# A change to a kernel

A Trainium2 kernel in raw Bass. Each change is traced through the code before it is run; then its result is given, and at the end why.

## The inputs

From the reference program:

~~~python
D_MODEL = 1024
BATCH = 1
SEQ = 1024
DEPTH = 2
HEAD_DIM = 64
A_HEADS = 4
A_QK = 2 * HEAD_DIM
A_V = 2 * HEAD_DIM
A_WIDTH = A_HEADS * A_V
B_HEADS = 8
B_DIM = HEAD_DIM
B_WIDTH = B_HEADS * B_DIM
DILATED_BRANCHES = ((128, 1), (512, 4), (2048, 16))
ATTN_BLOCK = 128
EVEN_IN = 2 * A_HEADS * A_QK + A_WIDTH + 3 * B_WIDTH
C_HEADS = 4
C_DK = D_MODEL // 2 // C_HEADS
C_DV = D_MODEL // C_HEADS
C_GATE_RANK = 16
C_TAU = 16.0
C_CHUNK = 64
ODD_IN = 2 * C_HEADS * C_DK + 2 * C_HEADS * C_DV + C_GATE_RANK
FFN_HIDDEN = -(-8 * D_MODEL // (3 * 256)) * 256
N_EVEN = (DEPTH + 1) // 2
N_ODD = DEPTH // 2
EPS = 1e-6
kernel_name = "hybrid_diffattn_dilated_gla_block"
f32 = jnp.float32
_drawn_inputs = setup_inputs
def setup_inputs(seed: int = 0) -> dict:
    key = jax.random.key(seed)
    ks = jax.random.split(key, 20)
    def w(k, shape, fan_in, gain=1.0):
        return jax.random.normal(k, shape, f32) * (gain * fan_in ** -0.5)
    return {
        "x": jax.random.normal(ks[0], (BATCH, SEQ, D_MODEL), f32),
        "c": jax.random.normal(ks[1], (BATCH, D_MODEL), f32),
        "ada_w": w(ks[2], (DEPTH, D_MODEL, 6 * D_MODEL), D_MODEL, 0.5),
        "ada_b": 0.01 * jax.random.normal(ks[3], (DEPTH, 6 * D_MODEL), f32),
        "norm_g": 1.0 + 0.02 * jax.random.normal(ks[4], (DEPTH, 4, D_MODEL), f32),
        "ev_w_in": w(ks[5], (N_EVEN, D_MODEL, EVEN_IN), D_MODEL),
        "ev_lambda": 0.1 * jax.random.normal(ks[6], (N_EVEN, 4, HEAD_DIM), f32),
        "ev_subln_g": 1.0 + 0.02 * jax.random.normal(ks[7], (N_EVEN, A_V), f32),
        "ev_w_out": w(ks[8], (N_EVEN, A_WIDTH + B_WIDTH, D_MODEL), A_WIDTH + B_WIDTH),
        "od_w_in": w(ks[9], (N_ODD, D_MODEL, ODD_IN), D_MODEL),
        "od_w_g2": w(ks[10], (N_ODD, C_GATE_RANK, C_HEADS * C_DK), C_GATE_RANK),
        "od_b_g2": 0.1 * jax.random.normal(ks[11], (N_ODD, C_HEADS * C_DK), f32),
        "od_head_g": 1.0 + 0.02 * jax.random.normal(ks[12], (N_ODD, C_DV), f32),
        "od_w_out": w(ks[13], (N_ODD, C_HEADS * C_DV, D_MODEL), C_HEADS * C_DV),
        "ffn_w_gate": w(ks[14], (DEPTH, D_MODEL, FFN_HIDDEN), D_MODEL),
        "ffn_w_up": w(ks[15], (DEPTH, D_MODEL, FFN_HIDDEN), D_MODEL),
        "ffn_w_down": w(ks[16], (DEPTH, FFN_HIDDEN, D_MODEL), FFN_HIDDEN),
    }
def setup_inputs(seed=0):
    import zlib
    import numpy as np
    out = dict(_drawn_inputs(seed))
    spreads = {}
    factors = {}
    for name, (base, spread) in spreads.items():
        noise = np.random.default_rng([zlib.crc32(name.encode()), seed]).standard_normal(out[name].shape)
        drawn = base * np.exp(spread * noise) if base else spread * noise
        out[name] = __import__('jax').numpy.asarray(drawn.astype(out[name].dtype))
    for name, factor in factors.items():
        out[name] = (out[name] * factor).astype(out[name].dtype)
    return out
~~~

## The kernel

This version passes the check below. Parts that the changes do not touch are left out, as marked.

~~~python
from contextlib import ExitStack
import math
import numpy as np
import concourse.bass as bass
from concourse import mybir
D = 1024
S = 1024
P = 128
KB = D // P
HALF = S // 2
A_HEADS, B_HEADS, HEAD_DIM = 4, 8, 64
C_HEADS, C_DK, C_DV, C_RANK, C_TAU = 4, 128, 256, 16, 16.0
FFN = 2816
FB = FFN // P
# ... lines 15 to 23 left out
PACK_FFN = [PACK_OUT[0] + KB, PACK_OUT[1] + KB]
PACK_UNITS = PACK_FFN[1] + FFN_UNITS
USE_IN, USE_OUT, USE_FFN = [0, 0], [0, 0], [0, 0]
USE_OUT[0] = 2 * NIN[0]
USE_FFN[0] = USE_OUT[0] + 2 * KB
USE_IN[1] = USE_FFN[0] + 2 * FFN_UNITS
USE_OUT[1] = USE_IN[1] + 2 * NIN[1]
USE_FFN[1] = USE_OUT[1] + 2 * KB
PAIRS_IN, PAIRS_OUT = 12, KB // 2
T_IN = [0, 2 * PAIRS_IN + 2 * PAIRS_OUT + 2 * FB]
T_OUT = [T_IN[0] + 2 * PAIRS_IN, T_IN[1] + 2 * PAIRS_IN]
T_FFN = [T_OUT[0] + 2 * PAIRS_OUT, T_OUT[1] + 2 * PAIRS_OUT]
def trunk_kernel(nc, xT, cT, weights, ada_w, ada_bT, norm_gT, lam_p, subln_g, w_g2, b_g2, head_g,
                 identity, distance, causal_bias, dilated_bias, level_masks, outT):
    f32, f32r, u8 = mybir.dt.float32, mybir.dt.float32r, mybir.dt.uint8
    ALU, ACT, AX = mybir.AluOpType, mybir.ActivationFunctionType, mybir.AxisListType
    ctx = ExitStack()
    with ctx:
        def sb(name, shape, dt=f32):
            return ctx.enter_context(nc.sbuf_tensor(name, shape, dt))
        def sem(name):
            return ctx.enter_context(nc.semaphore(name))
        proj = nc.dram_tensor("proj", [24, P, S], f32, kind="Internal").ap()
        x = sb("x", [P, KB, S])
        h_hi = sb("h_hi", [P, KB, HALF], f32r)
        h_lo = sb("h_lo", [P, KB, HALF], f32r)
        w_raw = sb("w_raw", [P, 2, 1024])
        w_hi = sb("w_hi", [P, 2, 1024], f32r)
        w_lo = sb("w_lo", [P, 2, 1024], f32r)
        a_hi = sb("a_hi", [P, 2, HALF], f32r)
        a_lo = sb("a_lo", [P, 2, HALF], f32r)
        ybuf = sb("ybuf", [P, 8 * HALF])
        arena = sb("arena", [P, 20736])
        glr = sb("glr", [P, S])
        rinv = sb("rinv", [P, 3, HALF])
        ident = sb("ident", [P, P])
        mean_w = sb("mean_w", [P, P])
        ones = sb("ones", [P, P])
        masks = sb("masks", [P, 8, P], u8)
        wg2 = sb("wg2", [P, P])
        bg2 = sb("bg2", [P, 1])
        cs = sb("cs", [P, KB])
        ada_b = sb("ada_b", [P, 96])
        mod = sb("mod", [P, 96])
        ng = sb("ng", [P, 64])
        gain = sb("gain", [P, 64])
        small = sb("small", [P, 128])
# ... lines 71 to 82 stand in the diff
        q_dup = arena[:, 8192:10240].rearrange("p (c t) -> p c t", c=2)
        k_dup = arena[:, 10240:12288].rearrange("p (c t) -> p c t", c=2)
        hf, lf = (t[:, :, :].rearrange("p k t -> p (k t)") for t in (h_hi, h_lo))
        wf, wg = (t[:, :, :].rearrange("p k t -> p (k t)") for t in (w_hi, w_lo))
# ... lines 87 to 95 left out
        bias = arena[:, 18432:20480].rearrange("p (c k) -> p c k", c=2)
# ... lines 97 to 117 left out
        eps_c = small[:, 78:79]
        sub_g = small[:, 79:80]
# ... lines 120 to 126 stand in the diff
        free0, free1 = sem("bank0_free"), sem("bank1_free")
        exp_g = sem("exp_gate_done")
        st_done = sem("proj_stored")
        ah_done, al_done = sem("a_hi_done"), sem("a_lo_done")
        dn_done, dn_ev0, dn_ev1 = sem("down_done"), sem("down_read_act"), sem("down_read_dve")
        xn_done, hh_done, hl_done = sem("xn_done"), sem("h_hi_done"), sem("h_lo_done")
        sq_done, ssum_done, mean_done = sem("square_done"), sem("square_summed"), sem("mean_done")
        root_done, rinv_done, x_upd = sem("root_done"), sem("rinv_done"), sem("x_updated")
        ada_full = [sem("ada_full0"), sem("ada_full1")]
        ada_used, acc_done, ada_mm, mod_done = sem("ada_used"), sem("ada_summed"), sem("ada_mm"), sem("mod_done")
        cs_done, setup_done, lam_dot, lam_exp = sem("silu_c_done"), sem("setup_done"), sem("lam_dot"), sem("lam_exp")
        glr_mm, glr_done = sem("gate_rank_mm"), sem("gate_rank_done")
# ... lines 139 to 145 left out
        ta_done, ta_free = sem("turned_a"), sem("turned_a_read")
        td_done, td_free = sem("turned_d"), sem("turned_d_read")
# ... lines 148 to 153 left out
        g_vt, g_vtr, g_kt, g_ktr = sem("g_v_turned"), sem("g_v_copied"), sem("g_k_turned"), sem("g_k_copied")
        g_o, g_or, g_u, g_st = sem("g_out"), sem("g_out_read"), sem("g_update"), sem("g_state")
        g_root, g_on, g_silu, g_ot, g_yt = sem("g_root"), sem("g_normed"), sem("g_silu_r"), sem("g_out_turned"), sem("g_y")
        waited = sem("wait_carried")
        block = ctx.enter_context(nc.Block())
# ... lines 159 to 173 stand in the diff
            return USE_IN[layer] + half * NIN[layer]
        def ffn_base(layer, half):
            return USE_FFN[layer] + half * FFN_UNITS
        def dn_idx(layer, half):
            return 2 * layer + half
        LANE = [8, 14]
# ... lines 180 to 192 left out
        def _(sp):
            sp.sem_inc(st_done, 16)
            sp.dma_start(cs[:, :], cT).then_inc(s_const, 16)
            sp.dma_start(ada_b[:, :], ada_bT).then_inc(s_const, 16)
            sp.dma_start(ng[:, :], norm_gT).then_inc(s_const, 16)
            sp.dma_start(ident[:, :], identity).then_inc(s_const, 16)
# ... lines 199 to 210 stand in the diff
            def unit(pack, use, s):
                sp.wait_ge(lo_done, use + 1)
                src = weights[pack] if isinstance(pack, int) else weights[bass.ds(pack, 1)].rearrange("u p n -> (u p) n")
                sp.dma_start(w_raw[:, s, :], src).then_inc(raw_full[s], 16)
# ... lines 215 to 270 left out
            def gated():
# ... lines 272 to 274 left out
                with sp.Fori(0, C_HEADS) as h:
                    def row(i, n=1):
                        return proj[bass.ds(i, n)].rearrange("u p n -> p u n")
                    sp.wait_ge(g_yt, 4 * h + 1)
                    sp.dma_start(wg2[0:C_RANK, :], w_g2[bass.ds(h, 1)].rearrange("u p n -> (u p) n")).then_inc(g_w, 16)
                    sp.dma_start(bg2[:, :], b_g2[bass.ds(h, 1)].rearrange("u p n -> (u p) n")).then_inc(g_w, 16)
                    sp.dma_start(gq, proj[bass.ds(h, 1)].rearrange("u p n -> (u p) n")).then_inc(g_qk, 16)
                    sp.dma_start(gk, proj[bass.ds(4 + h, 1)].rearrange("u p n -> (u p) n")).then_inc(g_qk, 16)
# ... lines 283 to 290 stand in the diff
                if layer == 0:
                    attention()
# ... lines 293 to 296 left out
                for half in range(2):
                    use = ffn_base(layer, half)
# ... lines 299 to 330 left out
                    lo(2 * i + s, s)
        @block.tensor
# ... lines 333 to 353 stand in the diff
                if n:
# ... lines 355 to 367 stand in the diff
                before = (lambda t: LANE[0] * b + t) if kind == 0 else (lambda t: LANE[0] * 4 + LANE[1] * (b - 4) + t)
                def turn_v():
                    pe.wait_ge(v_full, 16 * b + 16)
                    for lane in range(2):
                        pe.wait_ge((ta_free, td_free)[lane], before(0) + 1)
# ... lines 373 to 425 left out
            def attention():
# ... lines 427 to 432 left out
                pe.wait_ge(ta_free, 4 * sum(LANE) + 1)
                pe.wait_ge(td_free, 4 * sum(LANE) + 1)
            def gated():
# ... lines 436 to 441 stand in the diff
                    for n in range(2):
                        mm = pe.matmul(bank(n), wg2[:, :], glr[:, n * 512:(n + 1) * 512], start=True, stop=True)
                    mm.then_inc(g_z, 1)
# ... lines 445 to 495 left out
                pe.wait_ge(g_yt, 4 * C_HEADS + 1)
            def down(layer, half):
                use, d = ffn_base(layer, half) + 2 * FB, dn_idx(layer, half)
                tiles = T_FFN[layer] + FB * (half + 1)
                pe.wait_ge(free0, tiles + 1)
# ... lines 501 to 511 stand in the diff
                with pe.Fori(1, FB // 2 - 1) as i:
                    for s in range(2):
                        row(i, s, False, False)
                row(FB // 2 - 1, 0, False, False)
                row(FB // 2 - 1, 1, False, True)
                pe.wait_ge(dn_ev0, 4 * (d + 1))
                pe.wait_ge(dn_ev1, 4 * (d + 1))
# ... lines 519 to 554 stand in the diff
                a.sem_inc(count, 1)
            def hi_at(base, i, s):
                slot = (base + s) % 2
# ... lines 558 to 609 stand in the diff
                    if last:
                        return
                    a.wait_ge(qk_full, 128 * b + 128)
                    c = n // 2
                    dst, src = ((q_split, q_dup), (k_high, k_dup))[n % 2]
# ... lines 615 to 663 left out
            def gated():
                with a.Fori(0, C_HEADS) as h:
# ... lines 666 to 698 left out
                    a.activation(ms, ms, ACT.Sqrt, bias=eps_c, scale=1.0 / C_DV).then_inc(g_root, 1)
                    a.wait_ge(g_r, 16 * h + 16)
                    a.activation(gvr[:, :, :], gvr[:, :, :], ACT.Silu).then_inc(g_silu, 1)
            a.wait_ge(s_const, 128)
            a.activation(cs[:, :], cs[:, :], ACT.Silu).then_inc(cs_done, 1)
# ... lines 704 to 785 stand in the diff
                    .then_inc(xn_done, 1)
# ... lines 787 to 810 stand in the diff
            def ada_acc_at(g):
                if isinstance(g, int):
                    return ada_acc[:, g, :]
# ... lines 814 to 827 left out
            def project(layer, half):
                base, tiles = in_base(layer, half), T_IN[layer] + PAIRS_IN * half
                st = PAIRS_IN * (2 * layer + half)
                ada0 = [[8, 20], [32, 44]][layer][half]
# ... lines 832 to 849 stand in the diff
                v.drain()
# ... lines 851 to 940 left out
            def gated():
# ... lines 942 to 945 left out
                with v.Fori(0, C_HEADS) as h:
# ... lines 947 to 1005 left out
                    for b in range(2):
                        for n in range(2):
                            v.wait_ge(g_ot, 4 * h + 2 * b + n + 1)
                            dst = yT[:, bass.ds(2 * h + b, 1), n * 512:(n + 1) * 512].rearrange("p u t -> p (u t)")
                            v.scalar_tensor_tensor(dst, bank(2 * b + n), hg[:, b:b + 1], gvr[:, b, n * 512:(n + 1) * 512],
                                                   ALU.mult, ALU.mult).then_inc(g_yt, 1)
            junk = arena[:, 20480:20608]
            v.memset(mean_w[:, :], 1.0 / D)
# ... lines 1014 to 1023 stand in the diff
            v.drain().then_inc(lam_dot, 1)
            v.wait_ge(lam_exp, 1)
            v.tensor_tensor(neglam, lam2[:, 1:2], lam2[:, 0:1], ALU.subtract)
# ... lines 1027 to 1046 stand in the diff
                else:
# ... lines 1048 to 1076 stand in the diff
                    for u in range(FB):
                        v.wait_ge(ah_done, FB * d + u + 1)
                        v.tensor_tensor(a_lo[:, u % 2, :], act[:, u, :], a_hi[:, u % 2, :].bitcast(f32), ALU.subtract)\
                            .then_inc(al_done, 1)
                        if ahead and u % 2 == 0 and u < 16:
                            xn(nl, nk, nh, u // 2)
                        if ahead and u % 2 and 3 < u < 20:
                            h_low(h_job(nl, nk, nh), (u - 5) // 2, y3[:, (u - 5) // 2, :])
# ... lines 1085 to 1094 stand in the diff
    from concourse.bass_utils import run_bass_kernel_spmd
    f = np.float32
    x, c, ada_w, ada_b, norm_g = (np.asarray(t) for t in (x, c, ada_w, ada_b, norm_g))
    ffn = [np.asarray(t) for t in (ffn_w_gate, ffn_w_up, ffn_w_down)]
# ... lines 1099 to 1103 left out
    for layer, (w_in, w_out) in enumerate(((ev_w_in, ev_w_out), (od_w_in, od_w_out))):
# ... lines 1105 to 1110 left out
        at = PACK_FFN[layer]
# ... lines 1112 to 1139 left out
    args = [nc.dram_tensor(k, a.shape, mybir.dt.from_np(a.dtype), kind="ExternalInput").ap() for k, a in arrays.items()]
# ... lines 1141 to 1144 left out
~~~

## The check

Each version is built for the chip and then run in the instruction-level simulator with its race detector on. The run must end, and the outputs must be finite and agree with the reference within bounds. A version can fail by a data race, a semaphore race, a deadlock, NaN or inf, wrong values, a read of memory that it has not written, or a refusal by the build. The simulator fills memory that was never written with NaN and refuses most reads of bytes that still belong to an earlier tile.

## Change 1, to the kernel above

~~~diff
--- before.py
+++ after.py
@@ -71,12 +71,15 @@
         ps = ctx.enter_context(nc.psum_tensor("ps", [P, 4096], f32))
         def bank(b, n=512):
             return ps[:, b * 512:b * 512 + n]
-        lamv = ybuf[:, 0:256]
         y3 = ybuf[:, :].rearrange("p (k t) -> p k t", k=KB)
         yT = arena[:, 0:8192].rearrange("p (k t) -> p k t", k=KB)
         act = arena[:, 0:FB * HALF].rearrange("p (k t) -> p k t", k=FB)
-        silu_g = arena[:, FB * HALF:FB * HALF + HALF]
+        exp_buf = [arena[:, 11264:11776], arena[:, 19968:20480]]
         sq = arena[:, 11776:15872].rearrange("p (k t) -> p k t", k=KB)
+        y_out1 = arena[:, 15872:19968].rearrange("p (k t) -> p k t", k=KB)
+        ada_first = arena[:, 0:16384].rearrange("p (g u n) -> p g u n", g=2, u=KB)
+        acc_first = arena[:, 16384:18432].rearrange("p (g n) -> p g n", g=2)
+        lamv, mask_f = arena[:, 18432:18688], arena[:, 18688:19712]
         stage = arena[:, 0:1024].rearrange("p (s t) -> p s t", s=2)
         ada_raw = arena[:, 1024:3072].rearrange("p (s n) -> p s n", s=2)
         ada_acc = arena[:, 3072:6144].rearrange("p (g n) -> p g n", g=3)
@@ -120,7 +123,8 @@
         hg = small[:, 80:82]
         eblast = small[:, 82:90]
         r1 = small[:, 90:92]
-        s_const, s_x = sem("consts_loaded"), sem("x_loaded")
+        s_const, s_x = sem("consts_loaded"), [sem("x_loaded0"), sem("x_loaded1")]
+        ada_big = [sem(f"ada_first{i}") for i in range(4)]
         raw_full = [sem("raw_full0"), sem("raw_full1")]
         hi_done, lo_done = sem("w_hi_done"), sem("w_lo_done")
         unit_used = sem("unit_used")
@@ -159,15 +163,23 @@
         def h_job(layer, kind, half):
             return 6 * layer + 2 * kind + half
         def stat_job(layer, kind, half):
-            order = {(0, 0): 0, (0, 1): 1, (1, 0): 2, (2, 0): 3, (1, 1): 4, (2, 1): 5,
-                     (3, 0): 6, (4, 0): 7, (3, 1): 8}
-            if (layer, kind, half) == (1, 0, 0):
-                return 7
-            if layer == 0:
-                return order[(kind, half)]
-            return 9 + {(0, 1): 0, (1, 0): 1, (2, 0): 2, (1, 1): 3, (2, 1): 4, (3, 0): 5, (3, 1): 6}[(kind, half)]
+            return {(0, 0): 7, (0, 1): 9, (1, 0): 10, (2, 0): 11, (1, 1): 12, (2, 1): 13, (3, 0): 14, (3, 1): 15}[(kind, half)] \
+                if layer else \
+                {(0, 0): 0, (0, 1): 1, (1, 0): 2, (2, 0): 3, (1, 1): 4, (2, 1): 5, (3, 0): 6, (3, 1): 8}[(kind, half)]
+        def hosted(layer, phase, half):
+            if phase == "in" and half == 0:
+                return (((0, 3, 1), y3) if layer else None), (layer, 0, 1)
+            if phase == "out" and half == 1:
+                return ((layer, 1, 0), y3), (layer, 2, 0)
+            if phase == "ffn" and half == 0:
+                return ((layer, 1, 1), y_out1), (layer, 2, 1)
+            if phase == "ffn" and half == 1:
+                return ((layer, 3, 0), y3), (None if layer else (1, 0, 0))
+            return None, None
         def rinv_slot(kind, half):
             return half if kind in (0, 2) else 2
+        def fill_job(layer, kind, half):
+            return 2 * (2 * layer + (kind == 2)) + half
         def upd(layer, kind, half):
             return 4 * layer + (0 if kind == 1 else 2) + half + 1
         def in_base(layer, half):
@@ -199,12 +211,16 @@
             sp.dma_start(lamv, lam_p).then_inc(s_const, 16)
             sp.dma_start(sub_g, subln_g).then_inc(s_const, 16)
             sp.dma_start(hg, head_g).then_inc(s_const, 16)
-            sp.dma_start(ybuf[:, 1024:2048], level_masks.rearrange("p l i -> p (l i)")).then_inc(s_const, 16)
-            for half in range(2):
-                sp.dma_start(x[:, :, half * HALF:(half + 1) * HALF],
-                             xT.rearrange("(k p) t -> p k t", p=P)[:, :, half * HALF:(half + 1) * HALF]).then_inc(s_x, 16)
+            sp.dma_start(mask_f, level_masks.rearrange("p l i -> p (l i)")).then_inc(s_const, 16)
+            x_in = xT.rearrange("(k p) t -> p k t", p=P)
+            sp.dma_start(x[:, :, 0:HALF], x_in[:, :, 0:HALF]).then_inc(s_x[0], 16)
+            for g in range(2):
+                for u in range(0, KB, 4):
+                    sp.dma_start(ada_first[:, g, u:u + 4, :], ada_w[KB * g + u:KB * g + u + 4].rearrange("u p n -> p u n"))\
+                        .then_inc(ada_big[2 * g + u // 4], 16)
+            sp.dma_start(x[:, :, HALF:S], x_in[:, :, HALF:S]).then_inc(s_x[1], 16)
             def ada_pair(pair):
-                sp.wait_ge(ada_used, 2 * pair + 1)
+                sp.wait_ge(ada_used, 2 * (pair - 8) + 1)
                 for s in range(2):
                     sp.dma_start(ada_raw[:, s, :], ada_w[bass.ds(2 * pair + s, 1)] .rearrange("u p n -> (u p) n")
                                  if not isinstance(pair, int) else ada_w[2 * pair + s]).then_inc(ada_full[s], 16)
@@ -283,8 +299,7 @@
                     sp.dma_start(gvr[:, :, :], row(8 + 2 * h, 2)).then_inc(g_v, 16)
                     sp.wait_ge(g_vt, 4 * h + 4)
                     sp.dma_start(gvr[:, :, :], row(16 + 2 * h, 2)).then_inc(g_r, 16)
-            with sp.Fori(0, 8) as pair:
-                ada_pair(pair)
+            sp.wait_ge(mod_done, 1)
             for layer in range(2):
                 for half in range(2):
                     project(layer, half)
@@ -333,21 +348,46 @@
         def _(pe):
             pe.sem_inc(unit_used, 2)
             pe.sem_inc(pv_done, 1)
-            def passes(out, wsl, mh, ml, first, last):
-                s, a, b = wsl
-                pe.matmul(out, w_hi[:, s, a:b], mh, start=first, stop=False)
-                pe.matmul(out, w_hi[:, s, a:b], ml, start=False, stop=False)
-                return pe.matmul(out, w_lo[:, s, a:b], mh, start=False, stop=last)
-            def unit(use, s, b):
+            def unit(use, s, b, job=None):
+                pe.wait_ge(hi_done, use + 1)
+                for k in range(KB):
+                    w = w_hi[:, s, k * P:(k + 1) * P]
+                    if job is not None:
+                        pe.wait_ge(hl_done, KB * job + k + 1)
+                    pe.matmul(bank(b), w, h_hi[:, k, :], start=k == 0, stop=False)
+                    pe.matmul(bank(b), w, h_lo[:, k, :], start=False, stop=False)
                 pe.wait_ge(lo_done, use + 3)
                 for k in range(KB):
-                    mm = passes(bank(b), (s, k * P, (k + 1) * P), h_hi[:, k, :], h_lo[:, k, :], k == 0, k == KB - 1)
+                    mm = pe.matmul(bank(b), w_lo[:, s, k * P:(k + 1) * P], h_hi[:, k, :], start=False, stop=k == KB - 1)
                 mm.then_inc(unit_used, 1)
-            def pairs(use, tiles, n):
-                with pe.Fori(0, n) as i:
+            def two_pairs(use, tiles, i, job):
+                for j in range(2):
                     for s in range(2):
-                        pe.wait_ge((free0, free1)[s], tiles + i + 1)
-                        unit(use + 2 * i + s, (use + s) % 2, s)
+                        pe.wait_ge((free0, free1)[s], tiles + 2 * i + j)
+                        unit(use + 4 * i + 2 * j + s, (use + s) % 2, 2 * j + s, job if j == s == 0 else None)
+            def pairs(layer, phase, half, use, tiles, n, job):
+                post, pre = hosted(layer, phase, half)
+                if phase == "out":
+                    for i in range(PAIRS_OUT):
+                        for s in range(2):
+                            pe.wait_ge((free0, free1)[s], tiles + i)
+                            unit(use + 2 * i + s, (use + s) % 2, 2 * (i % 2) + s, job if i == s == 0 else None)
+                            if post and (i, s) == (0, 1):
+                                mean(*post[0])
+                            if pre and (i, s) == (PAIRS_OUT - 1, 0):
+                                mean(*pre)
+                    return
+                two_pairs(use, tiles, 0, job)
+                if post:
+                    mean(*post[0])
+                at = 1
+                if pre:
+                    two_pairs(use, tiles, 1, None)
+                    two_pairs(use, tiles, 2, None)
+                    mean(*pre)
+                    at = 3
+                with pe.Fori(at, n // 2) as i:
+                    two_pairs(use, tiles, i, None)
             def mean(layer, kind, half):
                 n = stat_job(layer, kind, half)
                 pe.wait_ge(ssum_done, n + 1)
@@ -355,13 +395,13 @@
                     pe.wait_ge(root_done, n)
                 pe.matmul(bank(7), mean_w[:, :], rinv[:, rinv_slot(kind, half), :], start=True, stop=True)\
                     .then_inc(mean_done, 1)
-            def ada_turn(n, groups):
+            def ada_turn(n, groups, acc=ada_acc):
                 pe.wait_ge(acc_done, n + 1)
                 if n:
                     pe.wait_ge(mod_done, n)
                 for g in range(groups):
                     for m in range(KB):
-                        mm = pe.matmul(bank(6)[:, g * 8 + m:g * 8 + m + 1], ada_acc[:, g, m * P:(m + 1) * P],
+                        mm = pe.matmul(bank(6)[:, g * 8 + m:g * 8 + m + 1], acc[:, g, m * P:(m + 1) * P],
                                        ones[:, 0:1], start=True, stop=True)
                 mm.then_inc(ada_mm, 1)
             def attention_block(kind, b, slot):
@@ -436,6 +476,7 @@
                 pe.wait_ge(free0, T_OUT[1] + 1)
                 pe.wait_ge(free1, T_OUT[1] + 1)
                 pe.wait_ge(glr_done, 2)
+                pe.wait_ge(mod_done, 5)
                 with pe.Fori(0, C_HEADS) as h:
                     pe.wait_ge(g_w, 32 * h + 32)
                     pe.wait_ge(g_yt, 4 * h + 1)
@@ -501,11 +542,19 @@
                 pe.wait_ge(free1, tiles + 1)
                 pe.wait_ge(root_done, [[6, 8], [14, 15]][layer][half])
                 def row(i, s, first, last):
-                    pe.wait_ge(lo_done, use + 2 * i + s + 3)
+                    u = use + 2 * i + s
+                    slot = (use + s) % 2
+                    cols = [slice(m * P, (m + 1) * P) for m in range(KB)]
+                    pe.wait_ge(hi_done, u + 1)
+                    pe.wait_ge(ah_done, FB * d + 2 * i + s + 1)
+                    for m in range(KB):
+                        pe.matmul(bank(m), w_hi[:, slot, cols[m]], a_hi[:, s, :], start=first, stop=False)
                     pe.wait_ge(al_done, FB * d + 2 * i + s + 1)
-                    slot = (use + s) % 2
                     for m in range(KB):
-                        mm = passes(bank(m), (slot, m * P, (m + 1) * P), a_hi[:, s, :], a_lo[:, s, :], first, last)
+                        pe.matmul(bank(m), w_hi[:, slot, cols[m]], a_lo[:, s, :], start=False, stop=False)
+                    pe.wait_ge(lo_done, u + 3)
+                    for m in range(KB):
+                        mm = pe.matmul(bank(m), w_lo[:, slot, cols[m]], a_hi[:, s, :], start=False, stop=last)
                     mm.then_inc(unit_used, 1)
                 row(0, 0, True, False)
                 row(0, 1, False, False)
@@ -519,36 +568,29 @@
             pe.wait_ge(s_const, 128)
             pe.wait_ge(setup_done, 1)
             mean(0, 0, 0)
-            mean(0, 0, 1)
-            ada_turn(0, 2)
+            ada_turn(0, 2, acc_first)
             for layer in range(2):
-                if layer == 1:
-                    mean(1, 0, 1)
                 for half in range(2):
-                    pe.wait_ge(hl_done, 8 * (h_job(layer, 0, half) + 1))
                     use = in_base(layer, half)
-                    pairs(use, T_IN[layer] + PAIRS_IN * half, PAIRS_IN)
+                    pairs(layer, "in", half, use, T_IN[layer] + PAIRS_IN * half, PAIRS_IN, h_job(layer, 0, half))
                     if layer == 1:
-                        unit(use + 24, (use + 24) % 2, 2)
-                        pe.matmul(bank(3)[:, 0:1], ident[:, :], ones[:, 0:1], start=True, stop=True).then_inc(glr_mm, 1)
-                        pe.wait_ge(glr_done, half + 1)
+                        if half:
+                            pe.wait_ge(glr_done, 1)
+                        unit(use + 24, (use + 24) % 2, 5)
+                        pe.matmul(bank(4)[:, 0:1], ident[:, :], ones[:, 0:1], start=True, stop=True).then_inc(glr_mm, 1)
                     ada_turn(1 + 2 * layer + half, [[3, 3], [3, 1]][layer][half])
                 if layer == 0:
                     attention()
                 else:
                     gated()
                 for half in range(2):
-                    pe.wait_ge(hl_done, 8 * (h_job(layer, 1, half) + 1))
-                    pairs(USE_OUT[layer] + KB * half, T_OUT[layer] + PAIRS_OUT * half, PAIRS_OUT)
-                    mean(layer, 1, half)
-                    mean(layer, 2, half)
+                    pairs(layer, "out", half, USE_OUT[layer] + KB * half, T_OUT[layer] + PAIRS_OUT * half, PAIRS_OUT,
+                          h_job(layer, 1, half))
                 for half in range(2):
-                    pe.wait_ge(hl_done, 8 * (h_job(layer, 2, half) + 1))
-                    pairs(ffn_base(layer, half), T_FFN[layer] + FB * half, FB)
+                    pairs(layer, "ffn", half, ffn_base(layer, half), T_FFN[layer] + FB * half, FB,
+                          h_job(layer, 2, half))
                     down(layer, half)
-                    mean(layer, 3, half)
-                    if layer == 0 and half == 0:
-                        mean(1, 0, 0)
+            mean(1, 3, 1)
         @block.scalar
         def _(a):
             for count in (free0, exp_done, ta_free, g_or):
@@ -558,52 +600,81 @@
                 a.wait_ge(raw_full[slot], 16 * ((base + s) // 2 + i) + 16)
                 a.wait_ge(unit_used, base + 2 * i + s + 1)
                 a.activation(w_hi[:, slot, :], w_raw[:, slot, :], ACT.Copy).then_inc(hi_done, 1)
-            def square(layer, kind, half):
+            def square(layer, kind, half, src):
                 n = stat_job(layer, kind, half)
                 if kind in (0, 2):
                     if layer == 0 and kind == 0:
-                        a.wait_ge(s_x, 32)
+                        a.wait_ge(s_x[half], 16)
                     else:
                         a.wait_ge(x_upd, upd(layer - (kind == 0), 3 if kind == 0 else 1, half))
                     src = x[:, :, half * HALF:(half + 1) * HALF]
+                elif kind == 3:
+                    a.wait_ge(dn_ev1, 4 * (dn_idx(layer, half) + 1))
                 else:
-                    src = y3
-                    if kind == 3:
-                        a.wait_ge(dn_ev1, 4 * (dn_idx(layer, half) + 1))
-                    else:
-                        a.wait_ge(free1, T_OUT[layer] + PAIRS_OUT * (half + 1) + 1)
+                    a.wait_ge(free1, T_OUT[layer] + PAIRS_OUT * (half + 1) + 1)
+                if kind in (1, 3):
                     a.drain()
                 if n:
                     a.wait_ge(ssum_done, n)
-                a.activation(sq[:, :, :], src, ACT.Square).then_inc(sq_done, 1)
-                a.wait_ge(mean_done, n + 1)
-                r = rinv[:, rinv_slot(kind, half), :]
-                a.activation(r, bank(7), ACT.Sqrt, bias=eps_c).then_inc(root_done, 1)
-            def modulate(layer, kind, half, k, first_unit):
-                j = h_job(layer, kind, half)
+                dst = y3 if n == 0 else sq
+                a.activation(dst[:, 0:4, :], src[:, 0:4, :], ACT.Square)
+                a.activation(dst[:, 4:8, :], src[:, 4:8, :], ACT.Square).then_inc(sq_done, 1)
+            def root(layer, kind, half):
+                a.wait_ge(mean_done, stat_job(layer, kind, half) + 1)
+                a.activation(rinv[:, rinv_slot(kind, half), :], bank(7), ACT.Sqrt, bias=eps_c).then_inc(root_done, 1)
+            def modulate(layer, kind, half, k):
                 g = 8 * (4 * layer + (0 if kind == 0 else 2)) + k
                 sh = 48 * layer + (0 if kind == 0 else 24) + k
-                aj = 2 * (2 * layer + (kind == 2)) + half
-                a.wait_ge(xn_done, 8 * aj + k + 1)
+                a.wait_ge(xn_done, 8 * fill_job(layer, kind, half) + k + 1)
+                a.activation(y3[:, k, :], y3[:, k, :], ACT.Identity, bias=mod[:, sh:sh + 1], scale=gain[:, g:g + 1])
+            def write_h(k, src, first_unit):
                 if k == 0:
+                    a.drain()
                     a.wait_ge(unit_used, first_unit + 2)
-                a.activation(y3[:, k, :], y3[:, k, :], ACT.Identity, bias=mod[:, sh:sh + 1], scale=gain[:, g:g + 1])
-                a.drain()
-                a.activation(h_hi[:, k, :], y3[:, k, :], ACT.Copy).then_inc(hh_done, 1)
+                a.activation(h_hi[:, k, :], src, ACT.Copy).then_inc(hh_done, 1)
+            def hooks(layer, phase, half):
+                post, pre = hosted(layer, phase, half)
+                at = {}
+                def put(n, f, *args):
+                    at.setdefault(n, []).append((f, args))
+                if post:
+                    put(-1, square, *post[0], post[1])
+                    put(0 if phase == "out" else 1, root, *post[0])
+                if pre:
+                    put(1 if phase == "out" else 3, square, *pre, None)
+                    put(2.5 if phase == "out" else 5, root, *pre)
+                    for k in range(KB):
+                        if phase == "in":
+                            put(6 + k // 2, modulate, *pre, k)
+                        if phase == "out":
+                            put(2.5, modulate, *pre, k)
+                return at
+            def run(at, n):
+                for f, args in at.get(n, []):
+                    f(*args)
             def project(layer, half):
                 base = in_base(layer, half)
                 st = PAIRS_IN * (2 * layer + half)
-                with a.Fori(0, PAIRS_IN) as i:
+                at = hooks(layer, "in", half)
+                def pair(i, j):
                     for s in range(2):
                         hi_at(base, i, s)
                     a.wait_ge(unit_used, base + 2 * i + 3)
                     a.wait_ge(st_done, 16 * (st + i) + 16)
-                    a.activation(stage[:, 0, :], bank(0), ACT.Copy).then_inc(free0, 1)
+                    a.activation(stage[:, 0, :], bank(2 * j), ACT.Copy).then_inc(free0, 1)
+                run(at, -1)
+                if at:
+                    for i in range(PAIRS_IN):
+                        pair(i, i % 2)
+                        run(at, i)
+                else:
+                    with a.Fori(0, PAIRS_IN // 2) as i:
+                        for j in range(2):
+                            pair(2 * i + j, j)
                 if layer == 1:
                     hi_at(base + 24, 0, 0)
                     a.wait_ge(glr_mm, half + 1)
-                    a.activation(glr[:, half * HALF:(half + 1) * HALF], bank(2), ACT.Copy)\
-                        .then_inc(glr_done, 1)
+                    a.activation(glr[:, half * HALF:(half + 1) * HALF], bank(5), ACT.Copy).then_inc(glr_done, 1)
             def attention():
                 a.wait_ge(lam_dot, 2)
                 def split(b, slot, n, last=False):
@@ -704,82 +775,96 @@
             a.wait_ge(setup_done, 1)
             a.wait_ge(lam_dot, 1)
             a.activation(lam2, lam2, ACT.Exp).then_inc(lam_exp, 1)
-            square(0, 0, 0)
-            square(0, 0, 1)
+            square(0, 0, 0, None)
+            root(0, 0, 0)
             a.wait_ge(mod_done, 1)
             for k in range(KB):
-                modulate(0, 0, 0, k, 0)
+                modulate(0, 0, 0, k)
+                a.drain()
+                write_h(k, y3[:, k, :], 0)
             for layer in range(2):
-                if layer == 1:
-                    square(1, 0, 1)
                 project(layer, 0)
                 for k in range(KB):
-                    modulate(layer, 0, 1, k, in_base(layer, 1))
+                    write_h(k, y3[:, k, :], in_base(layer, 1))
                 project(layer, 1)
                 if layer == 0:
                     attention()
+                    a.wait_ge(ta_free, 4 * sum(LANE) + 1)
+                    a.wait_ge(td_free, 4 * sum(LANE) + 1)
                 else:
                     gated()
+                    a.wait_ge(g_yt, 4 * C_HEADS + 1)
                 for half in range(2):
                     base = USE_OUT[layer] + KB * half
-                    if layer == 0:
-                        a.wait_ge(ta_free, 4 * sum(LANE) + 1)
-                        a.wait_ge(td_free, 4 * sum(LANE) + 1)
-                    else:
-                        a.wait_ge(g_yt, 4 * C_HEADS + 1)
-                    a.wait_ge(unit_used, base + 2)
                     for k in range(KB):
-                        a.activation(h_hi[:, k, :], yT[:, k, half * HALF:(half + 1) * HALF], ACT.Copy).then_inc(hh_done, 1)
+                        write_h(k, yT[:, k, half * HALF:(half + 1) * HALF], base)
+                        if k in (3, 7) and not half:
+                            hi_at(base, 0, k // 4)
+                    at = hooks(layer, "out", half)
                     if half:
-                        a.wait_ge(x_upd, upd(layer, 1, 0))
+                        hi_at(base, 0, 0)
+                        hi_at(base, 0, 1)
+                    run(at, -1)
                     for i in range(PAIRS_OUT):
+                        for s in range(2):
+                            if i:
+                                hi_at(base, i, s)
+                        run(at, i - 0.5)
+                        a.wait_ge(unit_used, base + 2 * i + 3)
+                        a.activation((y3, y_out1)[half][:, 2 * i, :], bank(2 * (i % 2)), ACT.Copy).then_inc(free0, 1)
+                        run(at, i)
+                for k in range(KB):
+                    write_h(k, y3[:, k, :], ffn_base(layer, 0))
+                for half in range(2):
+                    base, tiles, d = ffn_base(layer, half), T_FFN[layer] + FB * half, dn_idx(layer, half)
+                    def pair(i, j):
                         for s in range(2):
                             hi_at(base, i, s)
                         a.wait_ge(unit_used, base + 2 * i + 3)
-                        a.activation(y3[:, 2 * i, :], bank(0), ACT.Copy).then_inc(free0, 1)
-                    square(layer, 1, half)
-                    square(layer, 2, half)
-                for k in range(KB):
-                    modulate(layer, 2, 0, k, ffn_base(layer, 0))
-                for half in range(2):
-                    base, tiles = ffn_base(layer, half), T_FFN[layer] + FB * half
-                    with a.Fori(0, FB) as i:
-                        for s in range(2):
-                            hi_at(base, i, s)
-                        a.wait_ge(unit_used, base + 2 * i + 3)
-                        a.wait_ge(free1, tiles + i + 1)
-                        a.activation(silu_g, bank(0), ACT.Exp, scale=-1.0).then_inc(exp_g, 1)
-                    d = dn_idx(layer, half)
+                        a.wait_ge(free1, tiles + i)
+                        a.activation(exp_buf[j], bank(2 * j), ACT.Exp, scale=-1.0).then_inc(exp_g, 1)
+                    at = hooks(layer, "ffn", half)
+                    run(at, -1)
+                    for i in range(6):
+                        pair(i, i % 2)
+                        run(at, i)
+                    with a.Fori(3, FB // 2) as i:
+                        for j in range(2):
+                            pair(2 * i + j, j)
                     base += 2 * FB
                     for u in range(FB):
                         hi_at(base, u // 2, u % 2)
                         if u == 0:
                             a.wait_ge(free1, tiles + FB + 1)
                         a.activation(a_hi[:, u % 2, :], act[:, u, :], ACT.Copy).then_inc(ah_done, 1)
-                        if u % 2 and 1 < u < 18 and (layer, half) != (1, 1):
+                        if (layer, half) != (1, 1):
                             nl, nk, nh = (layer, 2, 1) if half == 0 else (1, 0, 0)
-                            modulate(nl, nk, nh, (u - 3) // 2, ffn_base(layer, half) + 2 * FB)
+                            if u % 2 == 0 and u < 16:
+                                modulate(nl, nk, nh, u // 2)
+                            if u % 2 and 2 < u < 19:
+                                a.drain()
+                                write_h((u - 3) // 2, y3[:, (u - 3) // 2, :], base)
                     a.wait_ge(unit_used, base + FB + 2)
                     if (layer, half) != (1, 1):
-                        nl, nk, nh = (layer, 2, 1) if half == 0 else (1, 0, 0)
                         a.wait_ge(hl_done, 8 * (h_job(nl, nk, nh) + 1))
                     for m in range(0, KB, 2):
                         a.activation(y3[:, m, :], bank(m), ACT.Copy).then_inc(dn_ev0, 1)
-                    square(layer, 3, half)
-                    if layer == 0 and half == 0:
-                        square(1, 0, 0)
+            square(1, 3, 1, y3)
+            root(1, 3, 1)
         @block.vector
         def _(v):
             for count in (free1, s_read[0], s_read[1], td_free, o_done, v_read, blk_done, w_done, g_st, g_yt, g_pred,
                           ada_used):
                 v.sem_inc(count, 1)
-            def rsum(layer, kind, half):
+            def sum_squares(layer, kind, half):
                 n = stat_job(layer, kind, half)
                 r = rinv[:, rinv_slot(kind, half), :]
                 v.wait_ge(sq_done, n + 1)
-                v.tensor_reduce(r, sq.rearrange("p k t -> p t k"), axis=AX.X, op=ALU.add).then_inc(ssum_done, 1)
-                v.wait_ge(root_done, n + 1)
-                v.reciprocal(r, r).then_inc(rinv_done, 1)
+                v.tensor_reduce(r, (sq if n else y3).rearrange("p k t -> p t k"), axis=AX.X, op=ALU.add).then_inc(ssum_done, 1)
+            def inverse(layer, kind, half):
+                r = rinv[:, rinv_slot(kind, half), :]
+                v.wait_ge(root_done, stat_job(layer, kind, half) + 1)
+                v.reciprocal(r, r)
                 v.drain()
             def xn(layer, kind, half, k):
                 v.tensor_tensor(y3[:, k, :], x[:, k, half * HALF:(half + 1) * HALF], rinv[:, half, :], ALU.mult)\
@@ -787,24 +872,47 @@
             def h_low(job, k, src):
                 v.wait_ge(hh_done, 8 * job + k + 1)
                 v.tensor_tensor(h_lo[:, k, :], src, h_hi[:, k, :].bitcast(f32), ALU.subtract).then_inc(hl_done, 1)
-            def fill(layer, kind, half):
+            def normed(layer, kind, half):
                 for k in range(KB):
                     xn(layer, kind, half, k)
-                    if k:
-                        h_low(h_job(layer, kind, half), k - 1, y3[:, k - 1, :])
-                h_low(h_job(layer, kind, half), KB - 1, y3[:, KB - 1, :])
-            def update(layer, kind, half):
+            def low(layer, kind, half, src):
+                for k in range(KB):
+                    h_low(h_job(layer, kind, half), k, src[:, k, :])
+            def scaled(y):
+                v.tensor_tensor(y, y, bcast_k(rinv[:, 2, :]), ALU.mult)
+            def update(layer, kind, half, y):
                 g = 8 * (4 * layer + kind)
-                v.tensor_tensor(y3, y3, bcast_k(rinv[:, 2, :]), ALU.mult)
                 v.drain()
                 for k in range(KB):
                     xs = x[:, k, half * HALF:(half + 1) * HALF]
-                    op = v.scalar_tensor_tensor(xs, y3[:, k, :], gain[:, g + k:g + k + 1], xs, ALU.mult, ALU.add)
+                    v.scalar_tensor_tensor(xs, y[:, k, :], gain[:, g + k:g + k + 1], xs, ALU.mult, ALU.add)
                 v.drain().then_inc(x_upd, 1)
+            def hooks(layer, phase, half):
+                post, pre = hosted(layer, phase, half)
+                at = {}
+                def put(n, f, *args):
+                    at.setdefault(n, []).append((f, args))
+                out = phase == "out"
+                if post:
+                    put(-1, sum_squares, *post[0])
+                    put(0 if out else 1, inverse, *post[0])
+                    put(0 if out else 1, scaled, post[1])
+                    put(1 if out else 2, update, *post[0], post[1])
+                if pre:
+                    put(2 if out else 3, sum_squares, *pre)
+                    put(2 if out else 5, inverse, *pre)
+                    if phase == "in":
+                        put(6, normed, *pre)
+                    if out:
+                        put(2, normed, *pre)
+                return at
+            def run(at, n):
+                for f, args in at.get(n, []):
+                    f(*args)
             def bcast_k(row):
                 return row.rearrange("p (u t) -> p u t", u=1).broadcast_to([P, KB, HALF])
             def ada_unit(g, k, s, pair):
-                v.wait_ge(ada_full[s], 16 * pair + 16)
+                v.wait_ge(ada_full[s], 16 * (pair - 8) + 16)
                 v.scalar_tensor_tensor(ada_acc_at(g), ada_raw[:, s, :], cs[:, k:k + 1], ada_acc_at(g),
                                        ALU.mult, ALU.add).then_inc(ada_used, 1)
                 v.drain()
@@ -832,18 +940,29 @@
                 groups = [[3, 3], [3, 1]][layer][half]
                 v.memset(ada_acc[:, 0:groups, :], 0.0)
                 v.drain()
-                def tile(i):
+                def tile(i, j):
                     v.wait_ge(unit_used, base + 2 * i + 4)
                     v.wait_ge(st_done, 16 * (st + i) + 16)
-                    v.tensor_copy(stage[:, 1, :], bank(1)).then_inc(free1, 1)
-                with v.Fori(0, groups) as g:
+                    v.tensor_copy(stage[:, 1, :], bank(2 * j + 1)).then_inc(free1, 1)
+                at = hooks(layer, "in", half)
+                def group(g):
                     for j in range(4):
                         for s in range(2):
                             ada_unit(g, 2 * j + s, s, ada0 + 4 * g + j)
-                        tile(4 * g + j)
+                        tile(4 * g + j, j % 2)
+                        if at:
+                            run(at, 4 * g + j)
+                run(at, -1)
+                if at:
+                    for g in range(groups):
+                        group(g)
+                else:
+                    with v.Fori(0, groups) as g:
+                        group(g)
                 if groups < 3:
-                    with v.Fori(4 * groups, PAIRS_IN) as i:
-                        tile(i)
+                    with v.Fori(2 * groups, PAIRS_IN // 2) as i:
+                        for j in range(2):
+                            tile(2 * i + j, j)
                 columns(1 + 2 * layer + half, ada0 // 4, groups)
             def attention():
                 v.memset(slope[:, 0:1], 1.0)
@@ -1014,10 +1133,9 @@
             v.memset(ones[:, :], 1.0)
             v.memset(wg2[:, :], 0.0)
             v.memset(eps_c, EPS)
-            v.memset(ada_acc[:, :, :], 0.0)
             v.drain().then_inc(setup_done, 1)
             v.wait_ge(s_const, 128)
-            v.tensor_copy(masks.rearrange("p l i -> p (l i)"), ybuf[:, 1024:2048])
+            v.tensor_copy(masks.rearrange("p l i -> p (l i)"), mask_f)
             for i in range(2):
                 v.tensor_tensor_reduce(out=junk[:, 64 * i:64 * i + 64], in0=lamv[:, 128 * i:128 * i + 64], in1=lamv[:, 128 * i + 64:128 * i + 128],
                                        scale=1.0, scalar=0.0, op0=ALU.mult, op1=ALU.add, accum_out=lam2[:, i:i + 1])
@@ -1027,20 +1145,25 @@
             v.drain()
             v.tensor_scalar(neglam, neglam, -LAM_INIT, None, ALU.add)
             v.drain().then_inc(lam_dot, 1)
-            rsum(0, 0, 0)
-            rsum(0, 0, 1)
             v.wait_ge(cs_done, 1)
-            with v.Fori(0, 2) as g:
-                for j in range(4):
-                    for s in range(2):
-                        ada_unit(g, 2 * j + s, s, 4 * g + j)
+            for g in range(2):
+                for k in range(KB):
+                    v.wait_ge(ada_big[2 * g + k // 4], 16)
+                    if k == 0:
+                        v.tensor_scalar(acc_first[:, g, :], ada_first[:, g, k, :], cs[:, k:k + 1], None, ALU.mult)
+                    else:
+                        v.scalar_tensor_tensor(acc_first[:, g, :], ada_first[:, g, k, :], cs[:, k:k + 1], acc_first[:, g, :],
+                                               ALU.mult, ALU.add)
+                    v.drain()
+                if g == 0:
+                    sum_squares(0, 0, 0)
             columns(0, 0, 2)
-            fill(0, 0, 0)
+            inverse(0, 0, 0)
+            normed(0, 0, 0)
+            low(0, 0, 0, y3)
             for layer in range(2):
-                if layer == 1:
-                    rsum(1, 0, 1)
                 project(layer, 0)
-                fill(layer, 0, 1)
+                low(layer, 0, 1, y3)
                 project(layer, 1)
                 if layer == 0:
                     attention()
@@ -1048,29 +1171,36 @@
                     gated()
                 for half in range(2):
                     base = USE_OUT[layer] + KB * half
-                    for k in range(KB):
-                        h_low(h_job(layer, 1, half), k, yT[:, k, half * HALF:(half + 1) * HALF])
+                    low(layer, 1, half, yT[:, :, half * HALF:(half + 1) * HALF])
+                    at = hooks(layer, "out", half)
+                    run(at, -1)
                     for i in range(PAIRS_OUT):
                         v.wait_ge(unit_used, base + 2 * i + 4)
-                        v.tensor_copy(y3[:, 2 * i + 1, :], bank(1)).then_inc(free1, 1)
-                    rsum(layer, 1, half)
-                    update(layer, 1, half)
-                    rsum(layer, 2, half)
-                fill(layer, 2, 0)
+                        v.tensor_copy((y3, y_out1)[half][:, 2 * i + 1, :], bank(2 * (i % 2) + 1)).then_inc(free1, 1)
+                        run(at, i)
+                low(layer, 2, 0, y3)
                 for half in range(2):
-                    base, tiles = ffn_base(layer, half), T_FFN[layer] + FB * half
-                    with v.Fori(0, FB) as i:
-                        v.wait_ge(exp_g, FB * dn_idx(layer, half) + i + 1)
-                        v.tensor_scalar(silu_g, silu_g, 1.0, None, ALU.add)
+                    base, tiles, d = ffn_base(layer, half), T_FFN[layer] + FB * half, dn_idx(layer, half)
+                    def pair(i, j):
+                        e = exp_buf[j]
+                        v.wait_ge(exp_g, FB * d + i + 1)
+                        v.tensor_scalar(e, e, 1.0, None, ALU.add)
                         v.drain()
-                        v.reciprocal(silu_g, silu_g)
+                        v.reciprocal(e, e)
                         v.drain()
-                        v.tensor_tensor(silu_g, bank(0), silu_g, ALU.mult).then_inc(free0, 1)
+                        v.tensor_tensor(e, bank(2 * j), e, ALU.mult).then_inc(free0, 1)
                         v.drain()
                         v.wait_ge(unit_used, base + 2 * i + 4)
-                        v.tensor_tensor(act[:, bass.ds(i, 1), :].rearrange("p u t -> p (u t)"), silu_g, bank(1), ALU.mult)\
-                            .then_inc(free1, 1)
-                    d = dn_idx(layer, half)
+                        dst = act[:, i, :] if isinstance(i, int) else act[:, bass.ds(i, 1), :].rearrange("p u t -> p (u t)")
+                        v.tensor_tensor(dst, e, bank(2 * j + 1), ALU.mult).then_inc(free1, 1)
+                    at = hooks(layer, "ffn", half)
+                    run(at, -1)
+                    for i in range(6):
+                        pair(i, i % 2)
+                        run(at, i)
+                    with v.Fori(3, FB // 2) as i:
+                        for j in range(2):
+                            pair(2 * i + j, j)
                     base += 2 * FB
                     ahead = (layer, half) != (1, 1)
                     nl, nk, nh = (layer, 2, 1) if half == 0 else (1, 0, 0)
@@ -1085,10 +1215,10 @@
                     v.wait_ge(unit_used, base + FB + 2)
                     for m in range(1, KB, 2):
                         v.tensor_copy(y3[:, m, :], bank(m)).then_inc(dn_ev1, 1)
-                    rsum(layer, 3, half)
-                    update(layer, 3, half)
-                    if layer == 0 and half == 0:
-                        rsum(1, 0, 0)
+            sum_squares(1, 3, 1)
+            inverse(1, 3, 1)
+            scaled(y3)
+            update(1, 3, 1, y3)
 def kernel(x, c, ada_w, ada_b, norm_g, ev_w_in, ev_lambda, ev_subln_g, ev_w_out, od_w_in, od_w_g2, od_b_g2,
            od_head_g, od_w_out, ffn_w_gate, ffn_w_up, ffn_w_down):
     import concourse.bacc as bacc
~~~

### Trace

1. Hunks in order.
- Views: `lamv` and `mask_f` move to the arena. `silu_g` becomes two `exp_buf`. New are `y_out1`, `ada_first` and `acc_first`.
- Semaphores: `s_x` splits in two and `ada_big` has four.
- `stat_job` is rewritten with the same numbers. `hosted` and `fill_job` are new.
- SP: bulk `ada_first` loads, x in halves, ada pairs counted from 8, and `sp.wait_ge(mod_done, 1)`.
- PE: `unit` runs the hi passes before the lo pass. Pairs rotate over banks 0-3 and means are hosted inside phases. `ada_turn` takes `acc`, `gated` waits for `mod_done` 5, `row` is split in three, and the gate rank uses banks 4 and 5.
- ACT and DVE: `square`/`root` and `sum_squares`/`inverse`/`scaled`/`update` run as hooks, with double exp buffers.

2. Arena columns. `act` is 0:11264 (22*512), `exp_buf[0]` 11264:11776, `sq` 11776:15872, `y_out1` 15872:19968, `exp_buf[1]` 19968:20480. These are disjoint. At start, `ada_first` is 0:16384, `acc_first` 16384:18432, `lamv` 18432:18688, `mask_f` 18688:19712 and `junk` 20480:20608, also disjoint. No tensor is added, so SBUF does not grow.

3. Prelude. Eight constant DMAs give `s_const` 128, the value waited for. Each `ada_big` has one DMA and is waited at 16. Could job 1 of `sq`, `stage` or `ada_raw` overwrite `ada_first` while it is read? ACT and SP both wait for `mod_done` 1, which needs DVE's accumulation and PE's turn of `acc_first`; DVE's `ada_acc` memset is behind its own reads. Job 0 therefore squares into `y3`, which no constant load uses any more, and `sum_squares` reads `y3` under the same test. `xn` writes `y3` only after that sum and a drain. ACT waits `s_x[half]`, and DVE reads x only behind `sq_done`, so each half of x is ordered.

4. Ada counts. `ada_used` starts at 1. Pair 8 waits for 1, pair 9 for 3, and pair 47 for 79, which is 1 + 2*39. `ada_full[s]` is waited at 16*(pair-8)+16, one DMA per pair on each semaphore. Groups 3, 3, 3, 1 cover pairs 8 to 47, so ten groups follow the first two.

5. Bank rotation. Tile t uses banks 2*(t%2) and 2*(t%2)+1, and PE waits `tiles + t` on counters that start at 1. That means tiles through t-2 are released. At t=0 the phase before may still hold its last tile, which is odd because 12, 4 and 22 are even; that is bank 2 or 3, while tile 0 takes 0 or 1. At t=1 bank 2 or 3 is needed, and the wait `tiles + 1` covers that last tile. The loop ends agree: for n=22, `Fori(3, 11)` covers 6 to 21 (on PE in layer 1 ffn 1, `Fori(1, 11)` covers 2 to 21); for n=12, `Fori(1, 6)` or `Fori(3, 6)`. For DVE with one group, `Fori(2, 6)` gives tiles 4 to 11.

6. Exp buffers. ACT waits `free1 >= tiles + i`, so DVE has finished pair i-2 and its buffer is free. `exp_g` orders ACT's PSUM read before DVE's read of the same bank, and `free0` is raised by DVE after it. Each DVE instruction has one PSUM operand.

7. Job order. The hosted sequence is 0; in 0: 1; out 1: 2, 3; ffn 0: 4, 5; ffn 1: 6, 7; layer 1 in 0: 8, 9; out 1: 10, 11; ffn 0: 12, 13; ffn 1: 14; end: 15. `stat_job` returns exactly these. `down` waits `root_done` 6, 8, 14, 15 before overwriting bank 7, matching the jobs ahead of it. `x_upd` values run 1 to 8 in the order of `upd`, and `fill_job` counts 0 to 7 in execution order.

8. Does "out", half 1, deadlock? ACT squares job 2, DVE sums, PE runs units (0,0), (0,1), then the mean. ACT's root is after tile 0 and DVE's inverse after its tile 0. DVE updates after tile 1; ACT's square of job 3 waits for that `x_upd`. DVE sums after tile 2. PE needs unit (3,0) before the mean; ACT issues both `hi_at(base, 3, s)` before `run(at, 2.5)`. The second needs `unit_used` base+8, that is units 0 to 5 and the initial 2, and those need only tiles already drained. Then come root, inverse, `normed` and `modulate`. No cycle.

9. Does "ffn" or "in" stall? The post mean follows pairs 0 and 1, and ACT and DVE wait for it only after pair 1. The pre square at 3 needs the update at 2. The pre mean follows pairs 4 and 5, whose slots need tiles 2 and 3; the roots wait after pair 5. In "in", `normed` is at 6 on DVE after tile 6, and ACT's modulates begin after its pair 6 with the weights already split. Evacuations precede each hook, so a store does not hang on the mean. SP's inner project lines are left out.

10. `y3` and `y_out1`. Half 0 of "out" fills `y3`, half 1 `y_out1`, so `normed(layer, 2, 0)` may reuse `y3` after update 1, which ends in a drain. ACT's even and DVE's odd columns meet at `free1` plus `a.drain()` for the square, and DVE reads ACT's columns only behind `sq_done`. In layer 1 "in", `y3` holds the down result until the update at 2, and `xn` writes it at 6. In the last `down`, ACT writes `y3` after `unit_used` base+FB+2, which depends on `al_done` from DVE behind its update.

11. `h_hi` and `down`. `write_h` drains and waits `first_unit + 2` at k=0, so all earlier units are done, and PE's per-k `hl_done` wait implies `hh_done`. In `down`, modulate k is at u=2k, `write_h` at 2k+3 after a drain, `h_low` at 2k+5. Slot u%2 of `a_hi` is rewritten after `hi_at` saw unit u-2 complete. PE reads `a_hi` behind `ah_done`, `a_lo` behind `al_done`, `w_hi` behind `hi_done` u+1 (initial 0) and `w_lo` behind `lo_done` u+3 (the same value as before).

12. Accumulation. The Trainium skill's PSUM page says a start clears the bits of the bank it writes. Each unit or row keeps one open group per bank, with `start` on the first pass only; a group's three kinds of pass are only reordered. The mean is in bank 7 and the ada columns in bank 6, apart from banks 0-3.

13. Gate rank. Bank 5 is read by ACT after `glr_mm`; the marker matmul goes to bank 4. Half 1 waits `glr_done` 1 before rewriting bank 5, and `gated` waits for 2. `columns` runs five times, so `mod_done` 5 is reachable. The start of `attention` on PE is left out; its closing waits on `ta_free` and `td_free` precede the out units.

14. Every traced place closes. The riskiest new access is `y_out1` and its hosted square inside the next phase, closed by `a.wait_ge(free1, T_OUT[layer] + PAIRS_OUT * (half + 1) + 1)` and the drain. What remains is a stall or race through left-out SP or attention lines. The forecast is a pass.

Verdict before the run: it passes the check (chance of passing: 82 in 100).

### Result

The version passed the check.

## Why change 1 passed

A near version failed with a data race:

~~~text
RaceCondition: Single-core race (core 0)
READ(ybuf) without proper synchronization with prior op WRITE(ybuf) which is Activation instruction #559, but this READ is only synchronized with Activation instructions through #558.
Prior Instruction I-8736 : ACT Activation wait:S[h_lo_done]>=48 out=[dt.float32@ybuf_set:[[4096, 128], [1, 512]]] in=[dt.float32@ps_set:[[4096, 128], [1, 512]], 0, 1, 0] func=ActivationFunctionType.Copy  update:S[down_read_act]++1
Current Instruction I-8742 : ACT Activation wait:S[square_summed]>=6 out=[dt.float32@arena_set+11776:[[20736, 128], [1, 2048]]] in=[dt.float32@ybuf_set:[[4096, 128], [1, 2048]], 0, 1, 0] func=ActivationFunctionType.Square 
~~~

From that version to this one:

~~~diff
--- before.py
+++ after.py
@@ -613,4 +613,6 @@
                 else:
                     a.wait_ge(free1, T_OUT[layer] + PAIRS_OUT * (half + 1) + 1)
+                if kind in (1, 3):
+                    a.drain()
                 if n:
                     a.wait_ge(ssum_done, n)
~~~

The easiest place to break is ACT reading columns that ACT itself has just written. At the end of a `down`, ACT copies the even columns, `a.activation(y3[:, m, :], bank(m), ACT.Copy)`. In the next ffn phase its `run(at, -1)` calls `square` with `(layer, 3, 0)` and `y3`, for the `down` of half 0. The wait in that branch, `a.wait_ge(dn_ev1, 4 * (dn_idx(layer, half) + 1))`, counts only DVE's odd columns, and `ssum_done` is DVE's too. For ACT's own copies the protection is `if kind in (1, 3):` with `a.drain()`. The earlier kernel had that drain in its else branch.

The near version lacks those two lines. Its message names a Copy to `ybuf` waiting `h_lo_done` >= 48, which is 8 * (h_job(0, 2, 1) + 1): the `m = 0` copy after layer 0, half 0. The reader is the Square into `arena_set+11776`, that is `sq`, waiting `square_summed` >= 6, which is job 6, (0, 3, 0). It was synchronized only through ACT #558, one short of #559.

The rule comes from the message: program order on ACT does not order a read after an unfinished ACT write. kind 1 (even columns by ACT, the rest behind `free1`) is not named, and there `write_h` at `k == 0` already runs `a.drain()` between ACT's copies and the square.

On a chip. No chip run of this version is shown, and a pass in the simulator leaves that open.

The trace in hindsight. The forecast was right. Step 10 decided it with "`free1` plus `a.drain()`", and step 14 repeats the drain. Both tie it to the out phase; for the down result in `y3` the wait beside the drain is on `dn_ev1`, and the near version raced on ACT's own copies of that result.

Step 6 is false in "Each DVE instruction has one PSUM operand": `tensor_scalar` and `reciprocal` have none, the two `tensor_tensor` have one each. Step 9 is false in "Evacuations precede each hook": `run(at, -1)` stands before the phase's first tile.

Step 9's SP inner project lines and step 13's start of attention rest on left-out lines; so does step 11's "initial 0" for `hi_done`, as far as unseen increments go. The pass settles those doubts for the simulator only.

To carry over. When a square or similar read is moved away from the copies that fill its source, list which engine wrote each column: here the wait on the other engine's counter does not cover ACT's own copies, which need a wait or an explicit `a.drain()` before the read.
